# A change to a kernel

A Trainium2 kernel in raw Bass. Each change is traced through the code before it is run; then its result is given, and at the end why.

## The inputs

From the reference program:

~~~python
D_MODEL = 1024
BATCH = 1
SEQ = 256
DEPTH = 2
GRID_W = 64
CTX_LEN = 256
RMS_EPS = 1e-6
ROPE_BASE = 10000.0
FNET_GROUPS = 4
FNET_GROUP_DIM = 64
FNET_WIDTH = FNET_GROUPS * FNET_GROUP_DIM
NA_HEADS = 12
NA_HEAD_DIM = 64
NA_WIDTH = NA_HEADS * NA_HEAD_DIM
NA_KH = 8
NA_KW = 16
NA_KEYW = 2 * NA_KW
NA_NCB = GRID_W // NA_KW
AB_IN = FNET_WIDTH + 3 * NA_WIDTH
AB_OUT = FNET_WIDTH + NA_WIDTH
RET_HEADS = 4
RET_DK = D_MODEL // RET_HEADS
RET_DV = 2 * RET_DK
RET_QK = RET_HEADS * RET_DK
RET_V = RET_HEADS * RET_DV
RET_IN = 2 * RET_QK + 2 * RET_V
RET_CHUNK = 128
N_EXPERTS = 16
N_GROUPS = 4
EXPERTS_PER_GROUP = N_EXPERTS // N_GROUPS
TOP_K = 2
D_EXPERT = D_MODEL // 2
DEPTH_2 = 1
EPS = 1e-6
ATTN_GROUPS = ((128, 1), (512, 4), (2048, 16))
N_GROUPS_2 = 3
HEADS_PER_GROUP = 8
HEAD_DIM = 64
ATTN_WIDTH = HEADS_PER_GROUP * HEAD_DIM
N_ATTN_HEADS = N_GROUPS_2 * HEADS_PER_GROUP
ATTN_QKV_COLS = N_GROUPS_2 * 3 * ATTN_WIDTH
NUM_BUCKETS = 32
REL_MAX_DISTANCE = 1024
def setup_inputs(seed=0):
    out = dict(first_inputs(seed))
    for name, value in second_inputs(seed + 1).items():
        if name != "x":
            out[name + "_2"] = value
    return out
def setup_inputs(seed=0):
    import zlib
    import numpy as np
    out = dict(_drawn_inputs(seed))
    spreads = {}
    factors = {'na_rpb': 8.0,
     'norm_w_2': 3.946,
     'q_norm_w_2': 8.0,
     'k_norm_w_2': 8.0,
     'rel_bias_2': 3.478,
     'lb_fwd_2': 3.077,
     'lb_bwd_2': 3.207,
     'hg_norm_w_2': 8.0}
    for name, (base, spread) in spreads.items():
        noise = np.random.default_rng([zlib.crc32(name.encode()), seed]).standard_normal(out[name].shape)
        drawn = base * np.exp(spread * noise) if base else spread * noise
        out[name] = jnp.asarray(drawn.astype(out[name].dtype))
    for name, factor in factors.items():
        out[name] = (out[name] * factor).astype(out[name].dtype)
    return out
~~~

## The kernel

This version passes the check below. Parts that the changes do not touch are left out, as marked.

~~~python
from contextlib import ExitStack
import numpy as np
import concourse.bass as bass
from concourse import mybir
F32 = mybir.dt.float32
BF16 = mybir.dt.bfloat16
F32R = mybir.dt.float32r
I32 = mybir.dt.int32
U32 = mybir.dt.uint32
ALU = mybir.AluOpType
ACT = mybir.ActivationFunctionType
AX = mybir.AxisListType
P = 128
D = 1024
KT = D // P
SEQ = 256
T = 2 * SEQ
CTX, LAT = slice(0, SEQ), slice(SEQ, T)
SLOTS = 3
BLK = 4096
# ... lines 21 to 30 left out
EXPERTS = 16
# ... lines 32 to 34 left out
BUCKETS = 32
HG = 8
CH = 32
NCH = SEQ // CH
B_ADA = 0
B_MIX = B_ADA + 24
B_MIXO = B_MIX + 5
B_MOE0 = B_MIXO + 2
B_RET = B_MOE0 + 48
B_RETO = B_RET + 12
B_MOE1 = B_RETO + 4
# ... lines 46 to 53 left out
def columns(*parts):
    at, out = 0, {}
# ... lines 56 to 59 left out
CST, CST_N = columns(("ident", P), ("ones", P), ("ones64", P), ("flip", P), ("flip64", P), ("tri", P), ("iota", P), ("tie", 16), ("tok", 8), ("row1", 16))
# ... lines 61 to 67 left out
def t5_bucket(rel):
    half = BUCKETS // 2
# ... lines 70 to 127 left out
def build(nc, w_all, h0, smalls, rpb, cst_d, ca_d, cb_d, cc_d, sel_d, toep_d, xtok_d, y_d, out_d):
    ctx = ExitStack()
    with ctx:
        def sb(name, cols):
            return ctx.enter_context(nc.sbuf_tensor(name, [P, cols], F32))
        def sem(name):
            return ctx.enter_context(nc.semaphore(name))
        ps = ctx.enter_context(nc.psum_tensor("ps", [P, 8, 512], F32))
        ring = sb("ring", SLOTS * BLK)
        hT = sb("hT", KT * T)[:, :].rearrange("p (k t) -> p k t", k=KT)
        XT = sb("XT", KT * T)[:, :].rearrange("p (k t) -> p k t", k=KT)
        cst = sb("cst", CST_N)
        sm = sb("sm", SM_N)
        c2s = sb("c2s", 2 * KT)
        modc = sb("modc", 2 * 96)[:, :].rearrange("p (l m s) -> p l m s", l=2, s=2)
        gains = sb("gains", 4 * 2 * KT)[:, :].rearrange("p (n m s) -> p n m s", n=4, s=2)
        inv_rms = sb("inv_rms", T)
        tiny = sb("tiny", 64)
        eps_col = tiny[:, 32:33]
        tick = ctx.enter_context(nc.sbuf_tensor("tick", [P, 32], mybir.dt.bfloat16))
# ... lines 148 to 159 stand in the diff
        ident = cst[:, CST["ident"]]
        ones = cst[:, CST["ones"]]
        ones64 = cst[:, CST["ones64"]]
        flip, flip64 = cst[:, CST["flip"]], cst[:, CST["flip64"]]
        def as_f32(rounded):
            return rounded.bitcast(F32)
# ... lines 166 to 182 left out
        xtok = area(0, 4096).rearrange("p (t c) -> p t c", t=4)
        slots = area(4096, 4096).bitcast(BF16).rearrange("p (t e s) -> p t e s", t=4, e=EXPERTS)
        xg = area(8192, 2048).rearrange("p (b c) -> p b c", b=2)
# ... lines 186 to 191 stand in the diff
        qR = area(0, 2048).rearrange("p (h ab t) -> p h ab t", h=4, ab=2)
        kR = area(2048, 4096).rearrange("p (h ab t) -> p h ab t", h=4, ab=2)
        vR = area(6144, 8192).rearrange("p (t c) -> p t c", t=4)
# ... lines 195 to 231 left out
        ld_cst, ld_sm, ld_h, ld_rpb, ld_ca, ld_cb, ld_cc = map(sem, (
            "ld_cst", "ld_sm", "ld_h", "ld_rpb", "ld_ca", "ld_cb", "ld_cc"))
        ld_sel = [sem(f"ld_sel{i}") for i in range(2)]
        ld_bias2 = [sem(f"ld_bias2{j}") for j in range(2)]
        w_full = [sem(f"w_full{j}") for j in range(SLOTS)]
        w_free = sem("w_free")
        c2_ready, mod_ready, tick_ready = sem("c2_ready"), sem("mod_ready"), sem("tick_ready")
        nm_sq, nm_ms, nm_std, nm_tmp, nm_x = map(sem, ("nm_sq", "nm_ms", "nm_std", "nm_tmp", "nm_x"))
        res_done = sem("res_done")
        dve_step, act_step = sem("dve_step"), sem("act_step")
        mx_mm, mx_ev = sem("mx_mm"), sem("mx_ev")
        fn_mm, fn_ev = sem("fn_mm"), sem("fn_ev")
        bias_ready = sem("bias_ready")
        na_s, na_neg, na_e, na_p, na_t, na_c, na_o, na_ev = map(sem, (
            "na_s", "na_neg", "na_e", "na_p", "na_t", "na_c", "na_o", "na_ev"))
        mo_mm, mo_ev = sem("mo_mm"), sem("mo_ev")
        rt_mm, rt_sig, gate_ready, gT_mm, gT_ev, gb_mm, gb_ev = map(sem, (
            "rt_mm", "rt_sig", "gate_ready", "gT_mm", "gT_ev", "gb_mm", "gb_ev"))
        up1, up3, silu_rdy, gated_rdy, hid_rdy, dn_mm, dn_free = map(sem, (
            "up1", "up3", "silu_rdy", "gated_rdy", "hid_rdy", "dn_mm", "dn_free"))
        xt_mm, xt_ev, x_st, sel_rdy, pos_mm, full_rdy, slots_rdy, ix_mm, ix_rdy = map(sem, (
# ... lines 253 to 259 stand in the diff
        c_ld = [sem(f"c_ld{i}") for i in range(2)]
        rp_mm, rp_ev, rope_done, lg_ready, dk_arg, dk_exp, dk_rdy, rs_mm, rs_rdy, ro_mm, ro_ev, rn_mm, rn_std, rn_rdy = \
            map(sem, ("rp_mm", "rp_ev", "rope_done", "lg_ready", "dk_arg", "dk_exp", "dk_rdy", "rs_mm", "rs_rdy",
                      "ro_mm", "ro_ev", "rn_mm", "rn_std", "rn_rdy"))
        y_mm, y_ev = sem("y_mm"), sem("y_ev")
        z1_mm, z1_ev, ib_mm, ib_ev = map(sem, ("z1_mm", "z1_ev", "ib_mm", "ib_ev"))
        f_rdy, lf_rdy, b_rdy, e_rdy = map(sem, ("f_rdy", "lf_rdy", "b_rdy", "e_rdy"))
        K_rdy, K_used, pt_rdy, ho_mm, ho_ev, hn_mm, hn_std, hg_done = map(sem, (
            "K_rdy", "K_used", "pt_rdy", "ho_mm", "ho_ev", "hn_mm", "hn_std", "hg_done"))
        lb_e, lb_s, tz_mm, tz_rdy, tz_st = map(sem, ("lb_e", "lb_s", "tz_mm", "tz_rdy", "tz_st"))
        z2_mm, z2_ev, v2_mm, v2_ev = map(sem, ("z2_mm", "z2_ev", "v2_mm", "v2_ev"))
        qn_sq, qn_mm, qn_std, qn_done = map(sem, ("qn_sq", "qn_mm", "qn_std", "qn_done"))
        at_s, at_neg, at_e, at_p, at_t, at_c, at_o, at_ev = map(sem, (
            "at_s", "at_neg", "at_e", "at_p", "at_t", "at_c", "at_o", "at_ev"))
        ya_mm, ya_ev, yb_mm, yb_ev, yo_mm, yo_ev, out_done = map(sem, (
            "ya_mm", "ya_ev", "yb_mm", "yb_ev", "yo_mm", "yo_ev", "out_done"))
        def slot(n, pattern=None, **kw):
            s = ring[:, (n % SLOTS) * BLK:(n % SLOTS + 1) * BLK]
            return s.rearrange(pattern, **kw) if pattern else s
# ... lines 279 to 283 left out
        def half(h):
# ... lines 285 to 294 left out
        def _(sp):
            sp.dma_start(sm[:, :], smalls).then_inc(ld_sm, 16)
            for j in range(SLOTS):
                sp.dma_start(slot(j), w_all[j]).then_inc(w_full[j], 16)
# ... lines 299 to 301 left out
            with sp.Fori(0, (N_BLK - SLOTS) // SLOTS) as i:
                for j in range(SLOTS):
                    sp.wait_ge(w_free, i * SLOTS + j + 1)
                    sp.dma_start(slot(j), w_all[i * SLOTS + SLOTS + j]).then_inc(w_full[j], 16)
            for n in range(N_BLK - (N_BLK - SLOTS) % SLOTS, N_BLK):
                sp.wait_ge(w_free, n - SLOTS + 1)
                sp.dma_start(slot(n), w_all[n]).then_inc(w_full[n % SLOTS], 16)
            sp.wait_ge(yo_ev, KT)
            sp.dma_start(out_d, XT[:, :, LAT]).then_inc(out_done, 16)
            sp.wait_ge(out_done, 16)
        @block.gpsimd
        def _(pool):
            def gather(layer):
                nt = 4 if layer == 0 else 2
                pool.wait_ge(ix_rdy, layer + 1)
                pool.wait_ge(x_st, 64 if layer == 0 else 96)
                for e in range(EXPERTS):
                    if e >= 2:
                        pool.wait_ge(f_x, EXPERTS * layer + e - 1)
# ... lines 321 to 351 left out
        def _(pe):
            def arrive(n):
                pe.wait_ge(w_full[n % SLOTS], 16 * (n // SLOTS + 1))
# ... lines 355 to 358 left out
            def release():
                nc.tensor.matmul(ps[0:32, 7, 0:2], tick[:, 0:32], tick[:, 0:2], start=True, stop=True).then_inc(w_free, 1)
            def used():
                nc.tensor.matmul(ps[0:32, 7, 0:2], tick[:, 0:32], tick[:, 0:2], start=True, stop=True).then_inc(split_used, 1)
# ... lines 363 to 368 left out
            def router(layer):
                tts = range(4) if layer == 0 else range(2)
                t0 = 0 if layer == 0 else SEQ
# ... lines 372 to 389 left out
            def spread_gates(layer):
# ... lines 391 to 393 left out
                for tt in tts:
                    last = nc.tensor.matmul(ps[0:16, 1, tt * P:(tt + 1) * P], rt[:, tt * 16:tt * 16 + 16], ident,
# ... lines 396 to 406 left out
            def routed(layer):
                for s_, n in ((up1, 64), (up3, 64), (hid_rdy, 2), (dn_free, 2), (dn_mm, 128), (gT_mm, 1), (gb_mm, 16)):
# ... lines 409 to 430 stand in the diff
                        pe.wait_ge(f_xa, e + c)
                        pe.wait_ge(f_xd, e + c)
                    for k in range(KT):
# ... lines 434 to 465 stand in the diff
                with pe.Fori(1, EXPERTS // 2 - 1) as i:
                    for j in range(2):
# ... lines 468 to 470 left out
                for m in range(KT):
                    if m >= 2:
                        pe.wait_ge(f_cT, KT * layer + m - 1)
                    for t in range(nt):
                        if m == 0:
                            pe.wait_ge(f_cmb, 4 * layer + t + 1)
# ... lines 477 to 484 stand in the diff
            def experts(layer):
                base = B_MOE0 if layer == 0 else B_MOE1
                t0, n = (0, T) if layer == 0 else (SEQ, SEQ)
                pe.sem_inc(hid_rdy, 2)
# ... lines 489 to 495 stand in the diff
                with pe.Fori(0, EXPERTS) as e:
                    for m in range(4):
                        pe.wait_ge(hid_rdy, e * 4 + (u0 + m + 1))
                        for j, wj, done in ((0, w1, up1), (1, w3, up3)):
# ... lines 500 to 506 stand in the diff
                    pe.wait_ge(hid_rdy, e * 4 + (u0 + 6))
                    for m in range(8):
                        pe.wait_ge(dn_free, e * 8 + (d0 + m + 1))
                        chain(ps[:, 4 + m % 2, 0:n],
                              [(w2[:, k, m * P:(m + 1) * P], hid[:, k, 0:n]) for k in range(4)]).then_inc(dn_mm, 1)
                    release()
# ... lines 513 to 534 stand in the diff
                            used()
            pe.wait_ge(ld_cst, 16)
            pe.wait_ge(mr_ev, 24 + 3)
            for m in range(96):
                last = nc.tensor.transpose(ps[:, 3, 4 * m:4 * m + 4], mod_rows[0:4, m * P:(m + 1) * P], ident[0:4, 0:4])
# ... lines 540 to 544 left out
            for b in range(5):
                arrive(B_MIX + b)
                w = slot(B_MIX + b, "p (k m) -> p k m", k=KT)
                for m in range((4, 4, 4, 2, 0)[b]):
                    if unit >= 4:
                        pe.wait_ge(mx_ev, unit - 3)
                    chain(ps[:, unit % 4, :],
                          [(w[:, k, m * P:(m + 1) * P], XT[:, k, :]) for k in range(KT)]).then_inc(mx_mm, 1)
                    unit += 1
                if b >= 3:
                    cols = slice(256, 512) if b == 3 else slice(0, 512)
                    for tt in range(4):
                        pe.wait_ge(mx_ev, unit - 3)
                        chain(ps[:, unit % 4, 0:cols.stop - cols.start],
                              [(XT[:, k, tt * P:(tt + 1) * P], w[:, k, cols]) for k in range(KT)]).then_inc(mx_mm, 1)
# ... lines 560 to 623 left out
            for b in range(12):
                arrive(B_RET + b)
                w = slot(B_RET + b, "p (k m) -> p k m", k=KT)
                for m in range(4):
                    if unit >= 4:
                        pe.wait_ge(rp_ev, unit - 3)
                    if 4 <= b < 8:
                        pairs = [(XT[:, k, m * P:(m + 1) * P], w[:, k]) for k in range(KT)]
                    else:
                        pairs = [(w[:, k, m * P:(m + 1) * P], XT[:, k, (0 if 2 <= b < 4 else SEQ):T]) for k in range(KT)]
# ... lines 634 to 701 left out
            def gla_scores(h):
                if h >= 2:
                    pe.wait_ge(pt_rdy, h - 1)
                for d in range(2):
                    pe.wait_ge(K_rdy, 2 * h + d + 1)
                    near, far = (0, 1) if d == 0 else (1, 0)
                    bank = 2 * (h % 2) + d
                    for c in range(NCH):
# ... lines 710 to 713 left out
                        if c // 4 == far:
                            at = SEQ + (c % 4) * CH
# ... lines 716 to 817 left out
        def _(act):
            def norm_in(i):
# ... lines 820 to 826 left out
                for k in range(KT):
                    nc.scalar.activation(XT[:, k, a:b], hT[:, k, a:b], ACT.Square).then_inc(nm_sq, 1)
                act.wait_ge(nm_ms, i + 1)
                nc.scalar.activation(inv_rms[:, 0:b - a], ps[:, 7, 0:b - a], ACT.Sqrt, bias=eps_col, scale=1.0 / D).then_inc(nm_std, 1)
            def norm_out(i):
                a, b = NORM_COLS[i]
                act.wait_ge(mod_ready, i // 2 + 1)
                for k in range(KT):
                    act.wait_ge(nm_tmp, KT * i + k + 1)
                    for seg in range(a // SEQ, 2):
                        part = XT[:, k, seg * SEQ:(seg + 1) * SEQ]
                        last = nc.scalar.activation(part, part, ACT.Identity, scale=gains[:, i, k, seg:seg + 1],
                                                    bias=modc[:, i // 2, 24 * (i % 2) + k, seg:seg + 1])
                    last.then_inc(nm_x, 1)
            def router(layer):
# ... lines 842 to 844 left out
                for tt in range(nt):
                    act.wait_ge(xt_mm, 4 * layer + tt + 1)
                    nc.scalar.activation(xtok[:, tt], ps[:, 1 + 2 * (tt % 2):3 + 2 * (tt % 2), :].rearrange("p b c -> p (b c)"),
                                         ACT.Copy).then_inc(xt_ev, 1)
                    act.wait_ge(xt_ev, 4 * layer + tt + 1)
                    act.dma_start(xtok_d[tt * P:(tt + 1) * P], xtok[:, tt]).then_inc(x_st, 16)
            def routed(layer):
# ... lines 852 to 879 stand in the diff
                    nc.scalar.activation(ey[:, j, 0:512], ps[:, 5, :], ACT.Copy).then_inc(f_ya, 1)
# ... lines 881 to 887 stand in the diff
                with act.Fori(1, EXPERTS // 2 - 1) as i:
                    for j in range(2):
                        turn(i * 2 + j, j, False, False, i)
# ... lines 891 to 897 stand in the diff
                nc.scalar.activation(gateT[0:EXPERTS, 0:nt * P], ps[0:EXPERTS, 1, 0:nt * P], ACT.Copy).then_inc(gT_ev, 1)
                for e in range(EXPERTS):
                    act.wait_ge(gb_mm, EXPERTS * layer + e + 1)
                    nc.scalar.activation(Gt[:, e, 0:nt * P], ps[:, 2 + e % 4, 0:nt * P], ACT.Copy).then_inc(gb_ev, 1)
# ... lines 902 to 909 left out
            nc.scalar.activation(c2s[:, :], sm[:, SM["c2"]], ACT.Silu).then_inc(c2_ready, 1)
            act.wait_ge(c2_ready, 1)
            act.wait_ge(tick_ready, 1)
            nc.scalar.activation(x_hi[:, 0, :, 0:2], c2s[:, :].rearrange("p (k s) -> p k s", s=2), ACT.Copy).then_inc(c2_ready, 1)
            def rows_out(i, j):
                act.wait_ge(mr_mm, i * 3 + (j + 1))
                nc.scalar.activation(mod_rows[0:4, bass.ds(i * 1536 + 512 * j, 512)], ps[0:4, j, :], ACT.Copy).then_inc(mr_ev, 1)
# ... lines 917 to 925 stand in the diff
                        rows_out(i - 1, 2)
            ada_turn(0, True)
            with act.Fori(1, 8) as i:
# ... lines 929 to 939 left out
            for u in range(22):
# ... lines 941 to 949 left out
                nc.scalar.activation(dst, ps[:, u % 4, 0:(256 if 14 <= u < 18 else 512)], ACT.Copy).then_inc(mx_ev, 1)
            for n, (seg, f) in enumerate((s, f) for s in range(2) for f in range(2)):
                act.wait_ge(fn_mm, 2 * n + 1)
                nc.scalar.activation(acs[:, 0], ps[:, 4, :].rearrange("p (t c) -> p t c", t=2), ACT.Copy).then_inc(fn_ev, 1)
                act.wait_ge(fn_mm, 2 * n + 2)
                nc.scalar.activation(XT[:, f, seg * SEQ:(seg + 1) * SEQ], ps[:, 5, 0:SEQ], ACT.Copy).then_inc(fn_ev, 1)
            for i in range(len(NA_UNITS) + 2):
# ... lines 957 to 963 left out
                if 0 <= i - 1 < len(NA_UNITS):
# ... lines 965 to 969 left out
                    nc.scalar.activation(probsT0[:, u % 2, 0:nk // P],
                                         ps[:, 3 + u % 2, 0:nk].rearrange("p (k q) -> p k q", q=P), ACT.Copy).then_inc(na_c, 1)
                if i >= 2:
# ... lines 973 to 975 left out
                    nc.scalar.activation(XT[half(h), 2 + h // 2, na_q(seg, q)], ps[half(h), 5 + u % 2, 0:P],
                                         ACT.Copy).then_inc(na_ev, 1)
# ... lines 978 to 1087 left out
        def _(dve):
# ... lines 1089 to 1145 left out
            def routed(layer):
                steps.append(steps[0])
                for s_, n in ((gated_rdy, 64), (hid_rdy, 64), (dn_free, 128)):
                    dve.sem_inc(s_, n)
# ... lines 1150 to 1154 left out
                at, val, top = rt2[:, 0:n16], rt2[:, 64:64 + n16], rt2[:, 128:128 + n16]
# ... lines 1156 to 1163 left out
                last.then_inc(slots_rdy, 1)
# ... lines 1165 to 1170 left out
                link(nc.vector.tensor_tensor(rsum, rsum, rmax, ALU.subtract))
                nc.vector.tensor_scalar(tok_row[:, 4:4 + nt], rsum, -1.0, None, ALU.add)
                link(nc.vector.tensor_tensor(tmp, top, gates, ALU.mult))
                link(nc.vector.tensor_tensor(tmp2, gates, tmp, ALU.subtract))
                nc.vector.tensor_reduce(gmax, te(tmp), AX.X, ALU.add)
                link(nc.vector.tensor_reduce(gmin, te(tmp2), AX.X, ALU.add))
                dve.wait_ge(ix_mm, layer + 1)
                pair = ps[:, 6, 0:32].rearrange("p (e h) -> p e h", h=2)
                link(nc.vector.tensor_copy(rt2[:, 384:416].rearrange("p (e h) -> p e h", h=2), pair))
# ... lines 1180 to 1214 stand in the diff
                with dve.Fori(1, EXPERTS // 2 - 1) as i:
                    for j in range(2):
                        turn(i * 2 + j, j, False, False, i)
# ... lines 1218 to 1220 left out
                for t in range(nt):
                    link(nc.vector.tensor_scalar(cg[:, 0, t], cg[:, 0, t], gmax[:, t:t + 1], None, ALU.mult))
                    nc.vector.scalar_tensor_tensor(cg[:, 0, t], cg[:, 1, t], gmin[:, t:t + 1], cg[:, 0, t], ALU.mult,
                                                   ALU.add).then_inc(f_cmb, 1)
                t0 = 0 if layer == 0 else SEQ
                for m in range(KT):
                    dve.wait_ge(f_c, KT * layer + m + 1)
                    for seg in range(t0 // SEQ, 2):
                        part = hT[:, m, seg * SEQ:(seg + 1) * SEQ]
                        last = nc.vector.scalar_tensor_tensor(part, ps[:, m % 2, seg * SEQ - t0:(seg + 1) * SEQ - t0],
                                                              modc[:, layer, 40 + m, seg:seg + 1], part, ALU.mult, ALU.add)
                    last.then_inc(f_cT if m < KT - 1 else res_done, 1)
# ... lines 1233 to 1240 stand in the diff
                dve.sem_inc(dve_step, after - steps[0])
                steps[0] = after
            def experts(layer):
                t0, n = (0, T) if layer == 0 else (SEQ, SEQ)
# ... lines 1245 to 1264 left out
                for m in range(KT):
                    for seg in range(t0 // SEQ, 2):
                        part = hT[:, m, seg * SEQ:(seg + 1) * SEQ]
                        last = nc.vector.scalar_tensor_tensor(part, acc[:, m, seg * SEQ - t0:(seg + 1) * SEQ - t0],
                                                              modc[:, layer, 40 + m, seg:seg + 1], part, ALU.mult, ALU.add)
                last.then_inc(res_done, 1)
            nc.vector.memset(tick[:, :], 0.0)
            nc.vector.memset(as_f32(x_hi[:, 0]), 0.0)
            nc.vector.memset(eps_col, EPS).then_inc(tick_ready, 1)
            dve.wait_ge(c2_ready, 2)
            nc.vector.tensor_tensor(x_hi[:, 0, :, 2:4], c2s[:, :].rearrange("p (k s) -> p k s", s=2), as_f32(x_hi[:, 0, :, 0:2]),
# ... lines 1276 to 1284 stand in the diff
            parts = area(13312, 384).rearrange("p (m s) -> p m s", s=4)
            link(nc.vector.tensor_copy(parts, ps[:, 3, 0:384].rearrange("p (m s) -> p m s", s=4)))
            for layer in range(2):
                part = parts[:, 48 * layer:48 * (layer + 1)]
                link(nc.vector.tensor_tensor(modc[:, layer], part[:, :, 0:2], part[:, :, 2:4], ALU.add))
# ... lines 1290 to 1324 left out
            for m in range(8):
                dve.wait_ge(mo_mm, m + 1)
                for seg in range(2):
                    part = hT[:, m, seg * SEQ:(seg + 1) * SEQ]
# ... lines 1329 to 1402 left out
            for d in range(2):
                dve.wait_ge(z1_ev, 6 + 4 * (d + 1))
                for h in range(HG):
                    at = 8 * d + h
# ... lines 1407 to 1431 left out
            def gla_keys(h):
                for d in range(2):
                    if h:
                        dve.wait_ge(K_used, 2 * (h - 1) + d + 1)
                    K = zf[:, d]
                    diag = bass.AP(tensor=arena, offset=d * 2048, ap=[[30400, P], [SEQ + CH, NCH], [1, CH]])
                    link(nc.vector.tensor_copy(diag, bc[:, d, h].rearrange("p (c t) -> p c t", t=CH)))
                    for c in range(1, NCH):
                        if d == 0:
                            to, of = K[:, c, 0:CH * c], K[:, c - 1, 0:CH * c]
                            dec = decs[:, d, h, c - 1:c]
                        else:
                            to, of = K[:, NCH - 1 - c, CH * (NCH - c):SEQ], K[:, NCH - c, CH * (NCH - c):SEQ]
# ... lines 1445 to 1479 left out
            for i in range(len(AT_UNITS) + 2):
# ... lines 1481 to 1493 left out
                if i >= 2:
# ... lines 1495 to 1497 left out
                    part = z2[half(h), h // 2, q * P:(q + 1) * P]
                    nc.vector.tensor_tensor(part, part, ps[half(h), 6 + u % 2, 0:P], ALU.mult).then_inc(at_ev, 1)
# ... lines 1500 to 1507 left out
            for m in range(8):
                dve.wait_ge(yo_mm, m + 1)
                nc.vector.tensor_tensor(XT[:, m, LAT], hT[:, m, LAT], ps[:, m % 4, 0:SEQ], ALU.add).then_inc(yo_ev, 1)
def columns_of(v):
    return np.ascontiguousarray(v.reshape(-1, P).T)
def weight_blocks(w, rows, cols):
    k, m = w.shape
    b = w.reshape(k // rows, rows // P, P, m // cols, cols)
    return b.transpose(0, 3, 2, 1, 4).reshape(-1, P, rows // P * cols)
def kernel(**inputs):
# ... lines 1518 to 1521 left out
    for layer in range(2):
        blocks.append(weight_blocks(a["ada_w"][layer], D, 512))
    blocks.append(weight_blocks(a["mixab_w_in"][0], D, 512))
# ... lines 1525 to 1531 stand in the diff
    rw = a["ret_w_in"][0]
    qk = rw[:, :2048].reshape(D, 8, 2, 2, 64).transpose(0, 1, 3, 2, 4).reshape(D, 2048)
    blocks.append(weight_blocks(qk, D, 512))
    blocks.append(weight_blocks(rw[:, 2048:], D, 512))
    blocks.append(weight_blocks(a["ret_w_out"][0], 2048, 256))
    blocks.append(expert_blocks(1))
    w2 = weight_blocks(a["w_in_2"][0], D, 512)
    order = [12, 13, 14, 15, 10, 11, 18, 19, 20, 21, 22, 23, 16, 17, 9, 0, 1, 3, 4, 6, 7, 2, 5, 8]
    blocks.append(w2[order])
    blocks.append(weight_blocks(a["w_proj_a_2"][0], 512, D))
    blocks.append(weight_blocks(a["w_proj_b_2"][0], D, 512))
    blocks.append(weight_blocks(a["w_out_2"][0], D, 512))
    w_all = np.concatenate(blocks)
    h0 = np.concatenate([a["ctx"][0], a["x"][0]]).T.reshape(KT, P, T).transpose(1, 0, 2)
    rows = lambda v: np.broadcast_to(v.reshape(1, -1), (P, v.size))
    c2 = np.stack([columns_of(a["c_ctx"]), columns_of(a["c"][0])], -1).reshape(P, 2 * KT)
# ... lines 1548 to 1569 left out
~~~

## The check

Each version is built for the chip and then run in the instruction-level simulator with its race detector on. The run must end, and the outputs must be finite and agree with the reference within bounds. A version can fail by a data race, a semaphore race, a deadlock, NaN or inf, wrong values, a read of memory that it has not written, or a refusal by the build. The simulator fills memory that was never written with NaN and refuses most reads of bytes that still belong to an earlier tile.

## Change 1, to the kernel above

~~~diff
--- before.py
+++ after.py
@@ -148,12 +148,11 @@
         with nc.sbuf_tensor("arena", [P, 30400], F32) as arena:
             pass
         lower = ctx.enter_context(nc.sbuf_tensor("lower", [P, 16064], F32))
-        w_hi, w_lo = (ctx.enter_context(nc.sbuf_tensor(n, [P, 2 * 2048], F32R))[:, :].rearrange("p (b c) -> p b c", b=2)
+        w_hi, w_lo = (ctx.enter_context(nc.sbuf_tensor(n, [P, BLK], F32R))[:, :].rearrange("p (q c) -> p q c", q=4)
                       for n in ("w_hi", "w_lo"))
         x_hi, x_lo = (ctx.enter_context(nc.sbuf_tensor(n, [P, 2 * D], F32R))[:, :].rearrange("p (b k s) -> p b k s", b=2, k=KT)
                       for n in ("x_hi", "x_lo"))
-        h_hi, h_lo = (ctx.enter_context(nc.sbuf_tensor(n, [P, 2 * 512], F32R))[:, :].rearrange("p (b k s) -> p b k s", b=2, k=4)
-                      for n in ("h_hi", "h_lo"))
+        last_part = sb("last_part", 30400 - 16064 - 2 * BLK - 2 * 2 * D)
         def area(at, cols):
             assert at + cols <= 30400
             return arena[:, at:at + cols]
@@ -186,6 +185,7 @@
         es = area(10240, 1024).rearrange("p (b f) -> p b f", b=2)
         eh = area(11264, 1024).rearrange("p (b f) -> p b f", b=2)
         ey = area(12288, 2048).rearrange("p (b c) -> p b c", b=2)
+        ehT = area(28352, 1024).rearrange("p (b k s) -> p b k s", b=2, k=4)
         cg = area(0, 8192).rearrange("p (w t c) -> p w t c", w=2, t=4)
         rt = area(14336, 1024)
         rt2 = area(15360, 512)
@@ -253,7 +253,7 @@
             "xt_mm", "xt_ev", "x_st", "sel_rdy", "pos_mm", "full_rdy", "slots_rdy", "ix_mm", "ix_rdy"))
         f_x, f_xa, f_xd, f_u1, f_u3, f_s, f_h, f_ht, f_he, f_d, f_ya, f_yd, f_cmb, f_cT = map(sem, (
             "f_x", "f_xa", "f_xd", "f_u1", "f_u3", "f_s", "f_h", "f_ht", "f_he", "f_d", "f_ya", "f_yd", "f_cmb", "f_cT"))
-        f_c, f_hh = sem("f_c"), sem("f_hh")
+        f_c = sem("f_c")
         hi_rdy, lo_rdy, split_used, mr_mm, mr_ev, mt_mm = map(sem, (
             "hi_rdy", "lo_rdy", "split_used", "mr_mm", "mr_ev", "mt_mm"))
         xg_ld, y_st = ([[sem(f"{n}{i}{j}") for j in range(2)] for i in range(2)] for n in ("xg_ld", "y_st"))
@@ -409,22 +409,26 @@
                     pe.sem_inc(s_, n)
                 nt = 4 if layer == 0 else 2
                 c = EXPERTS * layer
+                base = B_MOE0 if layer == 0 else B_MOE1
                 pe.wait_ge(slots_rdy, layer + 1)
                 for e in range(EXPERTS):
                     last = chain(ps[:, 6, 2 * e:2 * e + 2],
                                  [(slots[:, t, e], tok_bf[:, 2 * t:2 * t + 2]) for t in range(nt)])
                 last.then_inc(ix_mm, 1)
-                q0 = 48 + 6 * c
-                def half_block(e, n, q, pairs, done):
-                    pe.wait_ge(lo_rdy, e * 6 + (q0 + 2 * n + q + 1))
-                    if q:
+                q0 = 96 + 8 * c
+                def quarter(e, j, n, q, to, ks, cols, first, final, done=None):
+                    pe.wait_ge(lo_rdy, e * 8 + (q0 + 4 * n + q + 1))
+                    if q == 3:
                         release()
-                    for i, (xh, xl, at, to, first, final) in enumerate(pairs):
-                        for m, (a, b) in enumerate(((xh, w_hi), (xl, w_hi), (xh, w_lo))):
-                            last = nc.tensor.matmul(to, a, b[:, q, at:at + 512], start=(first and m == 0), stop=(final and m == 2))
-                        if final:
-                            last.then_inc(done, 1)
-                    used()
+                    for i, k in enumerate(ks):
+                        for m, (x, w) in enumerate(((x_hi, w_hi), (x_lo, w_hi), (x_hi, w_lo))):
+                            last = nc.tensor.matmul(to, x[:, j, k], w[:, q, i * cols:(i + 1) * cols],
+                                                    start=(first and i == 0 and m == 0), stop=(final and i == len(ks) - 1 and m == 2))
+                    if done is None:
+                        last.then_inc(split_used, 1)
+                    else:
+                        last.then_inc(done, 1)
+                        used()
                 def turn_rows(e, j, half_e, first):
                     pe.wait_ge(xg_ld[layer][j], half_e * 16 + 16)
                     if not first:
@@ -434,32 +438,50 @@
                         last = nc.tensor.transpose(ps[:, k // 4, (k % 4) * P:(k % 4 + 1) * P],
                                                    xg[:, j, k * P:(k + 1) * P], ident)
                     last.then_inc(f_x, 1)
+                def turn_hidden(j, c2):
+                    for k in (2 * c2, 2 * c2 + 1):
+                        last = nc.tensor.transpose(ps[:, 4, k * P:(k + 1) * P], eh[:, j, k * P:(k + 1) * P], ident)
+                    last.then_inc(f_ht, 1)
                 def turn(e, j, first, last_e, half_e):
                     some = not (first and j == 0)
                     pe.wait_ge(f_xa, e + (c + 1))
                     pe.wait_ge(f_xd, e + (c + 1))
-                    for n, bank, free, done in ((0, 2, f_s, f_u1), (1, 3, f_h, f_u3)):
-                        if some:
-                            pe.wait_ge(free, e + c)
-                        for q in range(2):
-                            half_block(e, n, q, [(x_hi[:, j, 4 * q + k], x_lo[:, j, 4 * q + k], 512 * k, ps[:, bank, :],
-                                                        q == 0 and k == 0, q == 1 and k == 3) for k in range(4)], done)
+                    if some:
+                        pe.wait_ge(f_s, e + c)
+                    for q in range(4):
+                        quarter(e, j, 0, q, ps[:, 2, :], (2 * q, 2 * q + 1), 512, q == 0, q == 3, f_u1 if q == 3 else None)
+                    if some:
+                        pe.wait_ge(f_h, e * 2 + 2 * c)
+                    for q in range(4):
+                        half, ks = q // 2, range(4 * (q % 2), 4 * (q % 2) + 4)
+                        quarter(e, j, 1, q, ps[:, (1, 3)[half], 0:256], ks, 256, q % 2 == 0, q % 2 == 1,
+                                f_u3 if q % 2 else None)
+                        if q == 2:
+                            pe.wait_ge(f_h, e * 2 + (2 * c + 1))
+                            if some:
+                                pe.wait_ge(f_he, e * 2 + 2 * c)
+                            turn_hidden(j, 0)
                     if not last_e:
                         turn_rows(e + 1, 1 - j, half_e + j, False)
-                    pe.wait_ge(f_h, e + (c + 1))
-                    if some:
-                        pe.wait_ge(f_he, e + c)
-                    for k in range(4):
-                        last = nc.tensor.transpose(ps[:, 4, k * P:(k + 1) * P], eh[:, j, k * P:(k + 1) * P], ident)
-                    last.then_inc(f_ht, 1)
-                    pe.wait_ge(f_he, e + (c + 1))
+                    pe.wait_ge(f_h, e * 2 + (2 * c + 2))
+                    pe.wait_ge(f_he, e * 2 + (2 * c + 1))
+                    turn_hidden(j, 1)
+                    b = base + 2
+                    pe.wait_ge(w_full[b % SLOTS], e * 16 + 16 * (b // SLOTS + 1))
+                    w2 = slot(b, "p (k m) -> p k m", k=4)
                     if some:
                         pe.wait_ge(f_ya, e + c)
                         pe.wait_ge(f_yd, e + c)
-                    for q in range(2):
-                        half_block(e, 2, q, [(h_hi[:, j, 2 * q + k], h_lo[:, j, 2 * q + k], 1024 * k + 512 * n, ps[:, 5 + n, :],
-                                                    q == 0 and k == 0, q == 1 and k == 1)
-                                                   for n in range(2) for k in range(2)], f_d)
+                    for c2 in range(2):
+                        if c2:
+                            pe.wait_ge(f_he, e * 2 + (2 * c + 2))
+                        for n in range(2):
+                            for k in (2 * c2, 2 * c2 + 1):
+                                last = nc.tensor.matmul(ps[:, 5 + n, :], ehT[:, j, k], w2[:, k, n * 512:(n + 1) * 512],
+                                                        start=(k == 0), stop=(k == 3))
+                            if c2:
+                                last.then_inc(f_d, 1)
+                    release()
                 turn_rows(0, 0, 0, layer == 0)
                 for j in range(2):
                     turn(j, j, True, False, 0)
@@ -477,8 +499,8 @@
                         last = nc.tensor.transpose(ps[:, m % 2, t * P:(t + 1) * P], cg[:, 0, t, m * P:(m + 1) * P], ident)
                     last.then_inc(f_c, 1)
             def dense(layer):
-                for s_, n in ((f_x, 16), (f_u1, 16), (f_u3, 16), (f_ht, 16), (f_d, 32), (ix_mm, 1), (f_c, 8),
-                              (split_used, 96)):
+                for s_, n in ((f_x, 16), (f_u1, 16), (f_u3, 32), (f_ht, 32), (f_d, 32), (ix_mm, 1), (f_c, 8),
+                              (split_used, 128)):
                     pe.sem_inc(s_, n)
                 spread_gates(layer)
                 experts(layer)
@@ -489,7 +511,10 @@
                 pe.sem_inc(dn_free, 2)
                 u0, d0 = (4 * EXPERTS + 2) * layer, (8 * EXPERTS + 2) * layer
                 w = [slot(base + j) for j in range(3)]
-                w1, w3 = (x.rearrange("p (k m) -> p k m", k=KT) for x in w[:2])
+                w1 = w[0].rearrange("p (k m) -> p k m", k=KT)
+                w1 = [w1[:, :, m * P:(m + 1) * P] for m in range(4)]
+                w3 = w[1].rearrange("p (c k m) -> p c k m", c=2, k=KT)
+                w3 = [w3[:, m // 2, :, m % 2 * P:(m % 2 + 1) * P] for m in range(4)]
                 w2 = w[2].rearrange("p (k m) -> p k m", k=4)
                 def arrive_e(e, n):
                     pe.wait_ge(w_full[n % SLOTS], e * 16 + 16 * (n // SLOTS + 1))
@@ -500,7 +525,7 @@
                             if m == 0:
                                 arrive_e(e, base + j)
                             chain(ps[:, 2 * (m % 2) + j, 0:n],
-                                  [(wj[:, k, m * P:(m + 1) * P], XT[:, k, t0:t0 + n]) for k in range(KT)]).then_inc(done, 1)
+                                  [(wj[m][:, k], XT[:, k, t0:t0 + n]) for k in range(KT)]).then_inc(done, 1)
                             if m == 3:
                                 release()
                     arrive_e(e, base + 2)
@@ -513,22 +538,22 @@
             pe.wait_ge(ld_sm, 16)
             pe.wait_ge(c2_ready, 3)
             pe.wait_ge(tick_ready, 1)
-            pe.sem_inc(split_used, 2)
+            pe.sem_inc(split_used, 4)
             pe.sem_inc(mr_ev, 3)
             with pe.Fori(0, 8) as i:
                 for j in range(3):
                     pe.wait_ge(mr_ev, i * 3 + (j + 1))
-                    for q in range(2):
-                        pe.wait_ge(lo_rdy, i * 6 + (2 * j + q + 1))
-                        if q:
+                    for q in range(4):
+                        pe.wait_ge(lo_rdy, i * 12 + (4 * j + q + 1))
+                        if q == 3:
                             release()
-                        for k in range(4):
+                        for k in range(2):
                             for part in (w_hi, w_lo):
-                                last = nc.tensor.matmul(ps[:, j, :], x_hi[:, 0, 4 * q + k],
+                                last = nc.tensor.matmul(ps[:, j, :], x_hi[:, 0, 2 * q + k],
                                                         part[:, q, 512 * k:512 * k + 512],
                                                         start=(q == 0 and k == 0 and part is w_hi),
-                                                        stop=(q == 1 and k == 3 and part is w_lo))
-                        if q == 0:
+                                                        stop=(q == 3 and k == 1 and part is w_lo))
+                        if q < 3:
                             last.then_inc(split_used, 1)
                         else:
                             last.then_inc(mr_mm, 1)
@@ -852,28 +877,26 @@
                 for s_, n in ((silu_rdy, 64), (gT_ev, 1), (gb_ev, 16)):
                     act.sem_inc(s_, n)
                 c = EXPERTS * layer
-                q0 = 48 + 6 * c
+                q0 = 96 + 8 * c
                 base = B_MOE0 if layer == 0 else B_MOE1
                 def copy_rows(e, j):
                     act.wait_ge(f_x, e + (c + 1))
                     nc.scalar.activation(x_hi[:, j], ps[:, 0:2, :].rearrange("p b (k s) -> p (b k) s", k=4), ACT.Copy).then_inc(f_xa, 1)
-                def split(e, n):
+                def split(e, n, qs):
                     b = base + n
-                    act.wait_ge(w_full[b % SLOTS], e * 16 + 16 * (b // SLOTS + 1))
-                    for q in range(2):
-                        act.wait_ge(split_used, e * 6 + (q0 + 2 * n + q + 1))
-                        nc.scalar.activation(w_hi[:, q], slot(b)[:, 2048 * q:2048 * (q + 1)], ACT.Copy).then_inc(hi_rdy, 1)
+                    for q in qs:
+                        if q == 0:
+                            act.wait_ge(w_full[b % SLOTS], e * 16 + 16 * (b // SLOTS + 1))
+                        act.wait_ge(split_used, e * 8 + (q0 + 4 * n + q + 1))
+                        nc.scalar.activation(w_hi[:, q], slot(b, "p (q c) -> p q c", q=4)[:, q], ACT.Copy).then_inc(hi_rdy, 1)
                 def turn(e, j, first, last_e, half_e):
-                    split(e, 1)
+                    split(e, 1, range(4))
                     act.wait_ge(f_u1, e + (c + 1))
                     nc.scalar.activation(es[:, j], ps[:, 2, :], ACT.Silu).then_inc(f_s, 1)
-                    split(e, 2)
                     if not last_e:
+                        split(e + 1, 0, (0, 1))
                         copy_rows(e + 1, 1 - j)
-                    act.wait_ge(f_ht, e + (c + 1))
-                    nc.scalar.activation(h_hi[:, j], ps[:, 4, :].rearrange("p (k s) -> p k s", k=4), ACT.Copy).then_inc(f_hh, 1)
-                    if not last_e:
-                        split(e + 1, 0)
+                        split(e + 1, 0, (2, 3))
                     act.wait_ge(f_d, e * 2 + (2 * c + 1))
                     if not first:
                         act.wait_ge(y_st[layer][j], half_e * 16)
@@ -881,7 +904,7 @@
                     act.wait_ge(f_ya, e + (c + 1))
                     act.wait_ge(f_yd, e + (c + 1))
                     act.dma_start(y_d[bass.ds(e * P, P)], ey[:, j]).then_inc(y_st[layer][j], 16)
-                split(0, 0)
+                split(0, 0, range(4))
                 copy_rows(0, 0)
                 for j in range(2):
                     turn(j, j, True, False, 0)
@@ -891,7 +914,7 @@
                 for j in range(2):
                     turn(EXPERTS - 2 + j, j, False, j == 1, EXPERTS // 2 - 1)
             def dense(layer):
-                for s_, n in ((f_xa, 16), (f_s, 16), (f_ya, 16), (f_hh, 16), (hi_rdy, 96)):
+                for s_, n in ((f_xa, 16), (f_s, 16), (f_ya, 16), (hi_rdy, 128)):
                     act.sem_inc(s_, n)
                 nt = 4 if layer == 0 else 2
                 act.wait_ge(gT_mm, layer + 1)
@@ -917,9 +940,9 @@
             def ada_turn(i, first):
                 for j in range(3):
                     act.wait_ge(w_full[j], i * 16 + 16)
-                    for q in range(2):
-                        act.wait_ge(split_used, i * 6 + (2 * j + q + 1))
-                        nc.scalar.activation(w_hi[:, q], slot(j)[:, 2048 * q:2048 * (q + 1)], ACT.Copy).then_inc(hi_rdy, 1)
+                    for q in range(4):
+                        act.wait_ge(split_used, i * 12 + (4 * j + q + 1))
+                        nc.scalar.activation(w_hi[:, q], slot(j, "p (q c) -> p q c", q=4)[:, q], ACT.Copy).then_inc(hi_rdy, 1)
                     if j:
                         rows_out(i, j - 1)
                     elif not first:
@@ -1180,35 +1203,40 @@
                 pair = rt2[:, 384:416].rearrange("p (e h) -> p e h", h=2)
                 nc.vector.scalar_tensor_tensor(slot_tok[:, :], pair[:, :, 1], float(P), pair[:, :, 0], ALU.mult,
                                                ALU.add).then_inc(ix_rdy, 1)
-                q0 = 48 + 6 * c
+                q0 = 96 + 8 * c
                 base = B_MOE0 if layer == 0 else B_MOE1
                 def copy_rows(e, j):
                     dve.wait_ge(f_xa, e + (c + 1))
                     nc.vector.tensor_tensor(x_lo[:, j], ps[:, 0:2, :].rearrange("p b (k s) -> p (b k) s", k=4),
                                             as_f32(x_hi[:, j]), ALU.subtract).then_inc(f_xd, 1)
-                def split(e, n):
-                    for q in range(2):
-                        dve.wait_ge(hi_rdy, e * 6 + (q0 + 2 * n + q + 1))
-                        nc.vector.tensor_tensor(w_lo[:, q], slot(base + n)[:, 2048 * q:2048 * (q + 1)], as_f32(w_hi[:, q]),
+                def split(e, n, qs):
+                    for q in qs:
+                        dve.wait_ge(hi_rdy, e * 8 + (q0 + 4 * n + q + 1))
+                        nc.vector.tensor_tensor(w_lo[:, q], slot(base + n, "p (q c) -> p q c", q=4)[:, q], as_f32(w_hi[:, q]),
                                                 ALU.subtract).then_inc(lo_rdy, 1)
+                def gate_half(e, j, c2):
+                    cols = slice(c2 * 256, c2 * 256 + 256)
+                    dve.wait_ge(f_u3, e * 2 + (2 * c + 1 + c2))
+                    if c2 == 0:
+                        dve.wait_ge(f_s, e + (c + 1))
+                    nc.vector.tensor_tensor(eh[:, j, cols], es[:, j, cols], ps[:, (1, 3)[c2], 0:256], ALU.mult).then_inc(f_h, 1)
+                    dve.wait_ge(f_ht, e * 2 + (2 * c + 1 + c2))
+                    nc.vector.tensor_copy(ehT[:, j, 2 * c2:2 * c2 + 2], ps[:, 4, cols].rearrange("p (k s) -> p k s", k=2)).then_inc(f_he, 1)
                 def turn(e, j, first, last_e, half_e):
-                    split(e, 1)
-                    dve.wait_ge(f_u3, e + (c + 1))
-                    dve.wait_ge(f_s, e + (c + 1))
-                    nc.vector.tensor_tensor(eh[:, j], es[:, j], ps[:, 3, :], ALU.mult).then_inc(f_h, 1)
-                    split(e, 2)
+                    split(e, 1, range(4))
+                    gate_half(e, j, 0)
                     if not last_e:
+                        split(e + 1, 0, (0,))
+                    gate_half(e, j, 1)
+                    if not last_e:
+                        split(e + 1, 0, (1,))
                         copy_rows(e + 1, 1 - j)
-                    dve.wait_ge(f_hh, e + (c + 1))
-                    nc.vector.tensor_tensor(h_lo[:, j], ps[:, 4, :].rearrange("p (k s) -> p k s", k=4),
-                                            as_f32(h_hi[:, j]), ALU.subtract).then_inc(f_he, 1)
-                    if not last_e:
-                        split(e + 1, 0)
+                        split(e + 1, 0, (2, 3))
                     dve.wait_ge(f_d, e * 2 + (2 * c + 2))
                     if not first:
                         dve.wait_ge(y_st[layer][j], half_e * 16)
                     nc.vector.tensor_copy(ey[:, j, 512:1024], ps[:, 6, :]).then_inc(f_yd, 1)
-                split(0, 0)
+                split(0, 0, range(4))
                 copy_rows(0, 0)
                 for j in range(2):
                     turn(j, j, True, False, 0)
@@ -1233,8 +1261,8 @@
                 dve.sem_inc(f_cT, 1)
                 steps.append(steps[0])
             def dense(layer):
-                for s_, n in ((f_xd, 16), (f_h, 16), (f_he, 16), (f_yd, 16), (f_cT, 8), (f_cmb, 4 if layer == 0 else 2),
-                              (ix_rdy, 1), (slots_rdy, 1), (lo_rdy, 96)):
+                for s_, n in ((f_xd, 16), (f_h, 32), (f_he, 32), (f_yd, 16), (f_cT, 8), (f_cmb, 4 if layer == 0 else 2),
+                              (ix_rdy, 1), (slots_rdy, 1), (lo_rdy, 128)):
                     dve.sem_inc(s_, n)
                 after, steps[0] = steps.pop(), steps.pop()
                 experts(layer)
@@ -1276,9 +1304,9 @@
                                     ALU.subtract).then_inc(c2_ready, 1)
             with dve.Fori(0, 8) as i:
                 for j in range(3):
-                    for q in range(2):
-                        dve.wait_ge(hi_rdy, i * 6 + (2 * j + q + 1))
-                        nc.vector.tensor_tensor(w_lo[:, q], slot(j)[:, 2048 * q:2048 * (q + 1)], as_f32(w_hi[:, q]),
+                    for q in range(4):
+                        dve.wait_ge(hi_rdy, i * 12 + (4 * j + q + 1))
+                        nc.vector.tensor_tensor(w_lo[:, q], slot(j, "p (q c) -> p q c", q=4)[:, q], as_f32(w_hi[:, q]),
                                                 ALU.subtract).then_inc(lo_rdy, 1)
             dve.wait_ge(ld_sm, 16)
             dve.wait_ge(mt_mm, 1)
@@ -1525,7 +1553,7 @@
     blocks.append(weight_blocks(a["mixab_w_out"][0], D, 512))
     def expert_blocks(layer):
         w1 = a["moe_w1"][layer].reshape(EXPERTS, KT, P, 512).transpose(0, 2, 1, 3).reshape(EXPERTS, P, BLK)
-        w3 = a["moe_w3"][layer].reshape(EXPERTS, KT, P, 512).transpose(0, 2, 1, 3).reshape(EXPERTS, P, BLK)
+        w3 = a["moe_w3"][layer].reshape(EXPERTS, KT, P, 2, 256).transpose(0, 2, 3, 1, 4).reshape(EXPERTS, P, BLK)
         w2 = a["moe_w2"][layer].reshape(EXPERTS, 4, P, D).transpose(0, 2, 1, 3).reshape(EXPERTS, P, BLK)
         return np.stack([w1, w3, w2], 1).reshape(3 * EXPERTS, P, BLK)
     blocks.append(expert_blocks(0))
~~~

### Trace

1. Hunks in order:
- Memory: `w_hi`/`w_lo` become four quarters, `h_hi`/`h_lo` go, and `last_part` fills the space.
- Views: new `ehT` at arena 28352. Semaphores: `f_hh` removed.
- PE routed: `quarter` and `turn_hidden`; u3 in banks 1 and 3, hidden transposes in bank 4, plain F32 down-projection from the ring into banks 5 and 6.
- PE dense: new counts, and `w1`/`w3` slice lists. PE ada: four quarters.
- ACT and DVE routed, dense and ada: the same quarters; `gate_half` added on DVE.
- Host: w3 laid out as [2][KT][256].

2. Space. Before: 16064 + 2·4096 + 2·2048 + 2·1024 = 30400 columns. Now `last_part` is 30400 − 16064 − 8192 − 4096 = 2048, so the sum is unchanged. It starts at 28352. `ehT` covers 28352 to 29376, clear of `x_lo`, which ends at 28352. `area` asserts only the upper end, and that holds.

3. Do the quarters match the data? w1 is k-major with 512 columns, so quarter q (1024 columns) holds k = 2q, 2q+1; the call passes `(2 * q, 2 * q + 1), 512`. The host's w3 transpose `(0, 2, 3, 1, 4)` gives [E, P, 2, KT, 256]. Quarter 0 is half 0 k 0–3, quarter 1 half 0 k 4–7, quarter 2 half 1 k 0–3, quarter 3 half 1 k 4–7. The code has `half = q // 2` and `ks = range(4 * (q % 2), ...)`, which agrees. In `experts`, `w3[:, m // 2, :, m % 2 * P:...]` picks columns 128m to 128m+127: m=3 gives half 1, offset 128, hence column 384. `wj[m][:, k]` is [P,128], as before.

4. Accumulation flags. u1: start at q=0, i=0, m=0; stop at q=3, i=1, m=2. u3 half 0 starts at q=0 and stops at q=1 in bank 1; half 1 starts at q=2 and stops at q=3 in bank 3. The PSUM page says a starting matmul clears its whole bank's bits, so a second open group in the bank would matter. Between q=2 and q=3 `turn_hidden(j, 0)` writes bank 4 and `release` writes bank 7, so neither touches bank 3. Down-projection groups n=0 and n=1 interleave but sit in banks 5 and 6, starting at k=0 and stopping at k=3. No group loses bits.

5. `split_used`. The seed is 4; quarter number g waits for g+1, meaning quarter g−4 was consumed. Ada: i=0, j=0, q=0..3 waits 1..4, met by the seed; j=1, q=0 waits 5, met after quarter 0. i=7, j=2, q=3 waits 84+8+3+1 = 96; final value 100. Each quarter gives one increment, either on its last matmul or through `used()`. Routed layer 0 begins with q0=96: e=0, n=0, q=0 waits 97. e=7, n=1, q=2 waits 56+96+4+3 = 159, needing 155 consumed. e=15, n=1, q=3 waits 224; the end value is 228. Layer 1 has q0=224 and first waits 225. `hi_rdy` and `lo_rdy` run 96, then +128 per layer, on the same indices. These counts are consistent.

6. Dense counts per layer: f_x 16, f_u1 16, f_u3 2·16=32, f_ht 32, f_d 32, f_h 32, f_he 32, and 128 for each quarter semaphore. `hid_rdy` and the w_free counts are untouched. Every changed one matches routed's increments.

7. Can bank 1 collide, now that u3 half 0 shares it with row transposes? Its first write in turn e follows `f_xa, e + (c + 1)` and `f_xd, e + (c + 1)`, so both copies of rows e are finished, and follows `f_h, e * 2 + 2 * c` when `some`. DVE reads it in `gate_half` 0 after the first f_u3. PE next writes it in `turn_rows(e + 1)`, after waiting `f_h, e * 2 + (2 * c + 1)`. ACT reads rows e+1 only after f_x from those transposes, so it also cannot overlap DVE's gate read. After expert 15, the combine transposes into banks 0 and 1 follow the same f_h wait. Closed by that wait.

8. Bank 3: DVE reads it in half 1 after the second f_u3; the next u3 phase of PE waits both halves through `f_h, e * 2 + 2 * c`. Bank 2: `f_s, e + c`. In the first turn of each layer `some` is false, but the f_xa and f_xd waits follow all earlier ACT and DVE work in program order. Nothing is open here.

9. Bank 4. `turn_hidden(j, 0)` waits f_he 2(e+c), so the previous expert's two reads are done. `turn_hidden(j, 1)` waits f_he 2(e+c)+1, hence DVE is finished with columns 0:256 before columns 256:512 are written. DVE reads the second half after f_ht reaches 2(e+c)+2. PE and DVE never hold the bank together.

10. `ehT`: every k is written before use. k 0,1 arrive with f_he 2(e+c)+1, waited before the c2=0 matmuls; k 2,3 with `f_he, e * 2 + (2 * c + 2)` before c2=1. Is there a write over a live read? Buffer j returns at e+2, and DVE at e waited f_d 2(e+c)+2, which covers all reads. Earlier users of the region: DVE's write follows f_s and f_ht, so it follows prior ACT and PE work too. The left-out area definitions may use these columns; the old h buffers covered them over the same phase.

11. `es` and `eh`. Silu of e overwrites es[j] from e−2; f_u1 of e comes from PE after it waited f_h for both halves of e−1, so the read is over. `eh[:, j, cols]` of e−2 was transposed before DVE's f_ht wait. Gate half 0 waits f_s.

12. w2 straight from the ring: does PE know it has arrived? For layer 0, b=33: slot 0, wait 16·12 + 16e; blocks 0,3,…,33 make twelve loads. For layer 1, b=97: slot 1, 16·33; blocks 1,4,…,97 make thirty-three. e=7 of layer 0 is block 54, the nineteenth load, and 112+192 = 304 = 16·19. `release()` comes after the last F32 matmul, and matmuls complete in program order by the TensorE page, so the slot is not refilled early. Release order stays n=0, n=1, w2. The n=0 and n=1 releases follow lo_rdy of q=3, by which ACT and DVE have read the whole slot.

13. Deadlock, turn 0. ACT makes n=1 quarters 0–3, needing n=0 quarters consumed; DVE follows. PE does n=0, then n=1 q 0,1,2, and waits f_h 1. DVE's gate half 0 needs f_u3 1 (q=1) and f_s (u1 done): available. DVE then waits f_ht 1, which PE gives. PE does q=3 and `turn_rows(1)`, then waits f_h 2. DVE first needs hi_rdy of expert 1's q=0: ACT after Silu needs n=1 q=0 consumed and the next block loaded, released at n=0 q=3. Both precede PE's block. Gate half 1 proceeds and waits f_ht 2; PE gives it after f_he 1. ACT's q=1 of n=0 needs n=1 q=1 consumed; its `copy_rows` needs f_x, issued before PE waits f_h 2; quarters 2 and 3 need n=1 q 2,3. DVE then copies rows, splits 1,2,3 and waits f_d. PE waits only f_ya, f_yd of the previous expert. A middle turn repeats this; the last omits the e+1 parts on all three engines. No cycle.

14. Write-over of split quarters: ACT rewrites w_hi[q] only after split_used shows PE consumed hi and lo, so DVE's subtract had also finished. x_hi/x_lo[1−j] are rewritten after f_x for e+1, later in PE order than the e−1 matmuls.

15. Operands: F32R × F32R for u1/u3, F32 × F32 for w2, outputs at most 512 fp32 in one bank, at most one PSUM input per DVE op, 4-byte writes. `half` is rebound only locally in `turn`, which does not call the helper. Unprinted lines may name `f_hh` or `h_hi`; nothing printed does.

16. Weighing: no fault was found. The riskiest new access is u3 half 0 in bank 1, closed by PE's `f_h` wait for 2(e+c)+1 before `turn_rows`. Next is the F32 w2 read, closed by the `w_full` wait and late `release()`. The forecast is a pass, with residual doubt over left-out lines.

Verdict before the run: it passes the check (chance of passing: 90 in 100).

### Result

The version passed the check.

## Why change 1 passed

A near version failed with a data race:

~~~text
PsumBankConflict: PSUM bank conflict (core 0): DVE READ(ps) and the earlier PE WRITE(ps) both use PSUM bank 3, partitions 0-31, and nothing orders them: the earlier instruction is PE instruction #1388 and engine DVE is only synchronized with PE instructions through #1375.
Prior Instruction I-1734 :  PE Matmult out=[dt.float32@ps_set+1792:[[4096, 128], [1, 256]]] in=[dt.float32r@w_lo_set+2816:[[4096, 128], [1, 256]], dt.float32r@x_hi_set+384:[[2048, 128], [1, 128]]] start_tensor_calc=False stop_tensor_calc=False tile_size=(128, 128) tile_position=(0, 0)  update:S[split_used]++1
[cut]
~~~

From that version to this one:

~~~diff
--- before.py
+++ after.py
@@ -153,4 +153,5 @@
         x_hi, x_lo = (ctx.enter_context(nc.sbuf_tensor(n, [P, 2 * D], F32R))[:, :].rearrange("p (b k s) -> p b k s", b=2, k=KT)
                       for n in ("x_hi", "x_lo"))
+        last_part = sb("last_part", 30400 - 16064 - 2 * BLK - 2 * 2 * D)
         def area(at, cols):
             assert at + cols <= 30400
@@ -454,5 +455,5 @@
                     for q in range(4):
                         half, ks = q // 2, range(4 * (q % 2), 4 * (q % 2) + 4)
-                        quarter(e, j, 1, q, ps[:, 3, half * 256:half * 256 + 256], ks, 256, q % 2 == 0, q % 2 == 1,
+                        quarter(e, j, 1, q, ps[:, (1, 3)[half], 0:256], ks, 256, q % 2 == 0, q % 2 == 1,
                                 f_u3 if q % 2 else None)
                         if q == 2:
@@ -464,4 +465,5 @@
                         turn_rows(e + 1, 1 - j, half_e + j, False)
                     pe.wait_ge(f_h, e * 2 + (2 * c + 2))
+                    pe.wait_ge(f_he, e * 2 + (2 * c + 1))
                     turn_hidden(j, 1)
                     b = base + 2
@@ -472,5 +474,6 @@
                         pe.wait_ge(f_yd, e + c)
                     for c2 in range(2):
-                        pe.wait_ge(f_he, e * 2 + (2 * c + 1 + c2))
+                        if c2:
+                            pe.wait_ge(f_he, e * 2 + (2 * c + 2))
                         for n in range(2):
                             for k in (2 * c2, 2 * c2 + 1):
@@ -1217,5 +1220,5 @@
                     if c2 == 0:
                         dve.wait_ge(f_s, e + (c + 1))
-                    nc.vector.tensor_tensor(eh[:, j, cols], es[:, j, cols], ps[:, 3, cols], ALU.mult).then_inc(f_h, 1)
+                    nc.vector.tensor_tensor(eh[:, j, cols], es[:, j, cols], ps[:, (1, 3)[c2], 0:256], ALU.mult).then_inc(f_h, 1)
                     dve.wait_ge(f_ht, e * 2 + (2 * c + 1 + c2))
                     nc.vector.tensor_copy(ehT[:, j, 2 * c2:2 * c2 + 2], ps[:, 4, cols].rearrange("p (k s) -> p k s", k=2)).then_inc(f_he, 1)
~~~

Each expert's `w3` projection is finished in two halves, and DVE multiplies half 0 by `es` while PE already computes half 1. That overlap is safe only if the halves sit in different PSUM banks: `ps[:, (1, 3)[half], 0:256]` on PE and `ps[:, (1, 3)[c2], 0:256]` on DVE.

The near version put both halves in bank 3. The message names a PE write at `ps_set+1792`, which is 3·512 + 256, the start of half 1. Its operand offsets `w_lo_set+2816` (2·1024 + 768) and `x_hi_set+384` make it the last matmul of quarter 2, with k = 3. The DVE read is likely half 0's multiply: it had waited only for the first `f_u3`, raised at q = 1, and PE waits for `f_h` only after quarter 2. Columns were disjoint, but the PSUM page counts a collision by bank and quadrant, and the message states the same by bank.

Bank 1 is free for half 0. Its row data was copied out before the `f_xa` and `f_xd` waits passed, and PE waits `pe.wait_ge(f_h, e * 2 + (2 * c + 1))` before `turn_rows` writes it again. In bank 4, the added `f_he` wait directly orders DVE's first copy before `turn_hidden(j, 1)`; its absence alone was not run.

On a chip. No chip run of this version is shown, and a pass in the simulator leaves that open.

The trace in hindsight. The forecast was right. Step 7 decided it, with steps 8 and 9: banks 1, 3 and 4 each get a wait between a DVE read and PE's next write. Step 7 did not spell out that half 0's read overlaps quarter 2's write, the near version's failure.

Step 13 is false in two places. "DVE then copies rows, splits 1,2,3": the code runs `split(e + 1, 0, (1,))`, then `copy_rows`, then `(2, 3)`. "PE waits only f_ya, f_yd of the previous expert": after the `f_he` 1 wait that the step names, PE also waits `w_full` for w2 and `f_he` 2. The missing waits are met by the load and DVE's second copy, so no cycle follows.

Steps 10 and 15 left unprinted area definitions and names open; the build and run settle both for the simulator.

To carry over. When a PSUM result is split so that another engine reads one part while TensorE computes the next, check that the parts lie in different banks (or at least different quadrants), since disjoint columns do not separate them. Then check the wait before each bank's next write.
